# A change to a kernel

A Trainium2 kernel in raw Bass. Each change is traced through the code before it is run; then its result is given, and at the end why.

## The inputs

From the reference program:

~~~python
D_MODEL = 1024
BATCH = 1
SEQ = 512
DEPTH = 1
GRID_W = 64
CTX_LEN = 256
SSD_EXPAND = 2
D_INNER = SSD_EXPAND * D_MODEL
SSD_HEADDIM = 64
SSD_HEADS = D_INNER // SSD_HEADDIM
SSD_GROUPS = 4
SSD_STATE = 128
SSD_CONV = 5
SSD_CHUNK = 128
D_BC = SSD_GROUPS * SSD_STATE
D_XBC = D_INNER + 2 * D_BC
POOL_WINDOWS = (2, 4, 8, 16)
POOL_WIDTH = D_MODEL
POOL_GROUPS = len(POOL_WINDOWS)
POOL_GROUP_DIM = POOL_WIDTH // POOL_GROUPS
IN_SPLITS = (D_INNER, D_INNER + D_XBC, D_INNER + D_XBC + 2 * SSD_HEADS,
             D_INNER + D_XBC + 2 * SSD_HEADS + POOL_WIDTH)
IN_COLS = IN_SPLITS[-1] + 2 * D_MODEL
MOE_GROUPS = 4
MOE_EXPERTS_PER_GROUP = 8
MOE_EXPERTS = MOE_GROUPS * MOE_EXPERTS_PER_GROUP
MOE_TOP_K = 2
D_EXPERT = 512
MOE_BLOCK = 256
DEEPNORM_ALPHA = (2.0 * DEPTH) ** 0.25
DEEPNORM_BETA = (8.0 * DEPTH) ** -0.25
NORM_EPS = 1e-5
HEAD_DIM = 64
ATTN_HEADS = 8
ATTN_WIDTH = ATTN_HEADS * HEAD_DIM
ROPE_DIM = HEAD_DIM // 4
ROPE_THETA = 500000.0
HG_HEADS = 4
def setup_inputs(seed=0):
    out = dict(first_inputs(seed))
    for name, value in second_inputs(seed + 1).items():
        if name != "x":
            out[name + "_2"] = value
    return out
def setup_inputs(seed=0):
    import zlib
    import numpy as np
    out = dict(_drawn_inputs(seed))
    spreads = {}
    factors = {'ctx': 3.192,
     'conv_b': 4.468,
     'd_skip': 3.529,
     'b_router_group': 4.961,
     'b_router_expert': 6.749,
     'ffn1_norm_2': 5.463,
     'mix_norm_2': 3.493,
     'q_norm_2': 8.0,
     'k_norm_2': 8.0,
     'hg_out_norm_2': 7.486,
     'ffn2_norm_2': 7.761}
    for name, (base, spread) in spreads.items():
        noise = np.random.default_rng([zlib.crc32(name.encode()), seed]).standard_normal(out[name].shape)
        drawn = base * np.exp(spread * noise) if base else spread * noise
        out[name] = __import__('jax').numpy.asarray(drawn.astype(out[name].dtype))
    for name, factor in factors.items():
        out[name] = (out[name] * factor).astype(out[name].dtype)
    return out
~~~

## The kernel

This version passes the check below. Parts that the changes do not touch are left out, as marked.

~~~python
from contextlib import ExitStack
import numpy as np
import concourse.bass as bass
from concourse import mybir
F32 = mybir.dt.float32
FR = mybir.dt.float32r
I32 = mybir.dt.int32
U32 = mybir.dt.uint32
ALU = mybir.AluOpType
ACT = mybir.ActivationFunctionType
AX = mybir.AxisListType
ALPHA = 2.0 ** 0.25
# ... lines 13 to 61 left out
    def next(self, key=None):
        self.n += self.step
        if key is not None:
            self.at[key] = self.n
        return self.sem, self.step
    def mark(self, key):
        self.at[key] = self.n
    def when(self, key):
        return self.sem, self.counted.get(key, 1)
# ... lines 71 to 75 left out
    def wait_ge(self, sem, value):
        if value > self.passed.get(sem.name, 0):
            self.e.wait_ge(sem, value)
            self.passed[sem.name] = value
class Banks:
# ... lines 81 to 84 left out
    def take(self, pe, key):
        i, signal, done = self.free.pop(0)
        if signal is not None:
            pe.wait_ge(*signal.when(done))
        self.of[key] = i
        return self.banks[i]
    def give(self, key, signal, done):
        self.free.append((self.of[key], signal, done))
# ... lines 93 to 117 left out
        self.slot, self.before, self.half, self.half_before = [], [], [], []
        self.taken, self.done, self.lends, self.backs = {}, {}, [], []
# ... lines 120 to 168 left out
        self.pe_out, self.dve_out, self.act_out = pe_out, dve_out, act_out
# ... lines 170 to 172 left out
        self.n, self.key, self.hi, self.lo = n, key, hi, lo
class Weights:
    def __init__(self, nc, I, source, slots, halves, events, loads, w_hi, w_lo, pe_out):
        self.nc, self.I, self.source, self.slots, self.halves = nc, I, source, slots, halves
        self.loads, self.w_hi, self.w_lo, self.pe_out = loads, w_hi, w_lo, pe_out
# ... lines 178 to 182 left out
    def take(self, pe, *key, kind="split"):
        n = self.n
        self.n += 1
        self.events.append(("take", key, kind))
        slot, half = (self.plan.slot[n], self.plan.half[n]) if self.plan.keys else (0, 0)
        shape = resolve(self.I, key).shape
        w = shape[1] * shape[2]
        if kind == "raw":
            pe.wait_ge(*self.loads[slot].when(n))
            return Tile(n, key, self.raw(slot, shape), None)
        pe.wait_ge(*(self.w_hi if kind == "whole" else self.w_lo).when(n))
        return Tile(n, key, *(self.halves[:, half, j, 0:w].rearrange("p (a b) -> p a b", a=shape[1]) for j in range(2)))
    def done(self, tile):
        self.events.append(("done", tile.key, None))
        self.pe_out.mark(("used", tile.n))
# ... lines 198 to 238 left out
    def hi(self, act, *key, taken=False, itself=False):
        while self.hi_made < (self.upto(key) if itself else self.end(key, taken)):
            n = self.hi_made
            self.hi_made += 1
            if self.plan.keys[n][1] == "raw":
                continue
            hi, _lo, raw = self.views(n)
            act.wait_ge(*self.loads[self.plan.slot[n]].when(n))
            if self.plan.half_before[n] is not None:
                act.wait_ge(*self.pe_out.when(("used", self.plan.half_before[n])))
            self.nc.scalar.activation(hi, raw, ACT.Copy).then_inc(*self.w_hi.next(n))
    def lo(self, dve, *key, taken=False, itself=False):
        while self.lo_made < (self.upto(key) if itself else self.end(key, taken)):
            n = self.lo_made
            self.lo_made += 1
            if self.plan.keys[n][1] != "split":
                continue
            hi, lo, raw = self.views(n)
            dve.wait_ge(*self.w_hi.when(n))
            self.nc.vector.tensor_tensor(lo, raw, hi.bitcast(F32), ALU.subtract).then_inc(*self.w_lo.next(n))
def build(nc, I, outT, counted):
# ... lines 260 to 263 left out
    with ctx:
        def sem(name):
            return ctx.enter_context(nc.semaphore(name))
        def signal(name, step=1):
            made[name] = Signal(sem(name), counted.get(name, {}), step)
            return made[name]
        psum = Banks([ctx.enter_context(nc.psum_tensor(f"bank{i}", [128, 512], F32)) for i in range(8)],
                     counted.get("banks", {}))
        pe, dve, act, pool, sp = (Engine(e) for e in (nc.tensor, nc.vector, nc.scalar, nc.gpsimd, nc.sync))
        pe_out, dve_out, act_out, pool_out = (signal(n) for n in ("pe_out", "dve_out", "act_out", "pool_out"))
        w_hi, w_lo = signal("w_hi"), signal("w_lo")
        w_load = [signal(f"w_load{i}", 16) for i in range(NRAW)]
        w_early = [signal(f"w_early{i}", 16) for i in range(NMORE)]
        w_more = [signal(f"w_more{i}", 16) for i in range(NMORE)]
        params_in, consts_in, x_again, ctx_in = (signal(n, 16) for n in ("params_in", "consts_in", "x_again", "ctx_in"))
        sel_in = signal("sel_in", 16)
        x_in = [signal(f"x_in{i}", 16) for i in range(2)]
        spilled = [signal(f"spilled{i}", 16) for i in range(2)]
        z_in = [signal(f"z_in{i}", 16) for i in range(2)]
        yz_out = [signal(f"yz_out{i}", 16) for i in range(2)]
# ... lines 284 to 289 stand in the diff
        base = nc.sbuf_base - 4 * WORDS
        at = [0]
        def place(name, shape, dt=F32, off=None):
# ... lines 293 to 295 left out
            o_ = at[0] if off is None else off
            w = (w + 7) // 8 * 8
            if off is None:
# ... lines 299 to 301 left out
        cur = [0]
        def here(name, shape, dt=F32):
            w = 1
            for x in shape[1:]:
                w *= x
            t_ = place(name, shape, dt, off=cur[0])
            cur[0] += (w + 7) // 8 * 8
            return t_
        def phase(start):
            cur[0] = start
# ... lines 312 to 314 left out
        YZD = nc.dram_tensor("yz_scratch", (16, 128, 512), F32, kind="Internal").ap()
# ... lines 316 to 332 left out
        RA = place("RA", [128, 512])
        TMP = [place(f"tmp{i}", [128, 512]) for i in range(6)]
# ... lines 335 to 376 left out
        assert cur[0] <= W0 + 4096 + 8192
# ... lines 378 to 382 left out
        ZB = [SQ2, RA]
        phase(W1)
        ACC = here("ACC", [128, 8, 512])
        AT = cur[0]
        YL_ = here("YL_", [128, 8, 512], FR)
        YH = here("YH", [128, 8, 512], FR)
        phase(W0)
        UU = [[here(f"U{i}{p}", [128, 4, 256], FR) for p in "hl"] for i in range(2)]
        phase(AT)
# ... lines 392 to 400 stand in the diff
        rt = here("rt", [128, 4900])
        LGT = here("LGT", [36, 512])
        assert cur[0] <= AT + 8192
        phase(W1)
        XG = [here(f"XG{i}", [128, 1024]) for i in range(2)]
        XGh = [here(f"XGh{i}", [128, 8, 128], FR) for i in range(2)]
        XGl = [here(f"XGl{i}", [128, 8, 128], FR) for i in range(2)]
        YO = [here(f"YO{i}", [128, 1024]) for i in range(2)]
        GT = [here(f"GT{i}", [128, 512]) for i in range(2)]
        GTh = [here(f"GTh{i}", [128, 4, 128], FR) for i in range(2)]
        GTl = [here(f"GTl{i}", [128, 4, 128], FR) for i in range(2)]
        more = here("more", [128, NMORE, 1024])
        phase(W1)
        YI = here("YI", [128, 4, 2, 1024])
        phase(W1)
        FAh = here("FAh", [128, 11, 512], FR)
        FAl = here("FAl", [128, 11, 512], FR)
        phase(W1)
# ... lines 419 to 496 left out
        ring = Weights(nc, I, lambda k: resolve(I, k),
                       [raw[:, i, :] for i in range(NRAW)] + [early[:, i, :] for i in range(NMORE)]
                       + [more[:, i, :] for i in range(NMORE)], HLB, counted.get("tiles", []),
                       w_load + w_early + w_more, w_hi, w_lo, pe_out)
        def prod(bank, parts, start=True, stop=True, ready=None):
            n = len(parts)
            for i, (ah, al, bh, bl) in enumerate(parts):
                if ready:
                    pe.wait_ge(*ready[i])
                mm(bank, ah, bh, start=(start and i == 0), stop=False)
                mm(bank, ah, bl, start=False, stop=False)
                ins = mm(bank, al, bh, start=False, stop=(stop and i == n - 1))
            return ins
        def feature(bank, w, xh, xl, k0=0, n=8, **kw):
            return prod(bank, [(w.hi[:, k, :], w.lo[:, k, :], xh[:, k0 + k, :], xl[:, k0 + k, :]) for k in range(n)],
                        **kw)
# ... lines 513 to 542 left out
        def pe_first(q, half):
            ks = range(4 * half, 4 * half + 4)
# ... lines 545 to 587 left out
        def pe_fill():
            for name in ("wz", "wg"):
                for q in range(FIRST if name == "wz" else 0, 16):
                    w = ring.take(pe, name, q)
                    bank = psum.take(pe, (name, q))
                    for half in range(2):
                        ks = range(4 * half, 4 * half + 4)
# ... lines 595 to 613 left out
        def pe_turn(key, srcs, signal, ready=None):
            bank = psum.take(pe, key)
            if ready:
                pe.wait_ge(*ready)
# ... lines 618 to 643 left out
        def pe_scan(gap):
            w = ring.take(pe, "wdt", 0)
            bank, bank2 = psum.take(pe, "dt"), psum.take(pe, "dtc")
            prod(bank[0:64, :], [(w.hi[:, k, :], w.lo[:, k, :], HTh[:, k, :], HTl[:, k, :]) for k in range(8)],
                 ready=[dve_out.when(("ht", k)) for k in range(8)]).then_inc(*pe_out.next("dt"))
            psum.give("dt", act_out, "dt")
            prod(bank2[0:64, 0:256], [(w.hi[:, k, :], w.lo[:, k, :], HCh[:, k, :], HCl[:, k, :]) for k in range(8)],
                 ready=[dve_out.when(("hc", k)) for k in range(8)]).then_inc(*pe_out.next("dtc"))
# ... lines 652 to 694 left out
            for g in range(4):
                made = []
                for kind, xc in ORDER[g]:
# ... lines 698 to 700 left out
                    feature(bank[:, :], w, HTh, HTl).then_inc(*pe_out.next(("conv", xc)))
                    psum.give(("conv", xc), act_out, ("in", xc))
                    if kind != "c":
                        bank = psum.take(pe, ("convc", xc))
                        pe.wait_ge(*dve_out.when(("hc", 7)))
                        feature(bank[:, 0:256], w, HCh, HCl).then_inc(*pe_out.next(("convc", xc)))
# ... lines 707 to 727 left out
                for d in range(2):
                    bank = psum.take(pe, ("state", g, d))
                    pe.wait_ge(*dve_out.when(("xcw", g, d)))
                    pe.wait_ge(*dve_out.when(("turnc", 16 + g)))
# ... lines 732 to 735 left out
                for step in range(4):
# ... lines 737 to 756 left out
                    for d in range(2):
                        psum.give(("off", g, step, d), dve_out, ("tq", g, step, d))
# ... lines 759 to 775 left out
            return gating
        def pe_rms(name):
            bank = psum.take(pe, ("square", name))
# ... lines 779 to 792 stand in the diff
                    psum.give(("wa", n, c), dve_out if n else act_out, ("wa", n, c))
                if n == 0:
                    for _g in gating:
                        pass
                    bank = psum.take(pe, "yzsum")
# ... lines 798 to 803 stand in the diff
                    U = UU[g % 2]
                    ws = [ring.take(pe, "pm", g, a, kind="whole") for a in range(2)]
                    for j in range(2):
                        bank = psum.take(pe, ("pm", g, j))
# ... lines 808 to 812 left out
                                ins = mm(bank[:, a:b], U[p][:, i, cols(j)], ws[i // 2].hi[:, i % 2, a:b], start=first_,
                                         stop=(i == 3 and p == 1))
                        ins.then_inc(*pe_out.next(("pm", g, j)))
# ... lines 816 to 821 stand in the diff
                    if g % 2 == 0:
                        pw = ring.take(pe, "pw", 2 * g)
                    for m in range(2):
                        bank = psum.take(pe, ("pw", g, m))
                        kk = 2 * (g % 2)
                        pe.wait_ge(*dve_out.when(("pm", g, 1)))
                        prod(bank[:, :], [(pw.hi[:, kk + k, cols(m)], pw.lo[:, kk + k, cols(m)], D[0][:, k, :],
                                           D[1][:, k, :]) for k in range(2)]).then_inc(*pe_out.next(("pw", g, m)))
# ... lines 830 to 847 stand in the diff
                    raw_wr = ring.take(pe, "wr", 1, kind="raw")
                    bank = psum.take(pe, "gw")
                    pe.wait_ge(*dve_out.when("hgb"))
# ... lines 851 to 855 left out
                elif c == 1:
                    bank = psum.take(pe, ("shift", 1))
                    pe.wait_ge(*dve_out.when(("wo", 0)))
                    mm(bank[:, :], K("o128"), XT[:, 0, :], start=True, stop=True).then_inc(*pe_out.next(("shift", 1)))
                elif c == 6:
# ... lines 861 to 993 left out
        def pe_ffn(name, w1, w3, w2):
            for half in range(2):
                for f in range(11):
                    for w_ in (w1, w3):
                        w = ring.take(pe, w_, 11 * half + f)
                        bank = psum.take(pe, (w_, half, f))
                        feature(bank[:, :], w, HTh, HTl, ready=[dve_out.when((name, k)) for k in range(8)]).then_inc(
# ... lines 1001 to 1006 left out
                for c in range(8):
# ... lines 1008 to 1013 left out
                    feature(bank[:, :], w, FAh, FAl, k0=8, n=3, start=False,
                            ready=[dve_out.when(("fa", name, half, f)) for f in range(8, 11)]).then_inc(
# ... lines 1016 to 1020 left out
        def pe_qk():
            for n in range(10):
                if n < 8:
                    w = ring.take(pe, "w2in", n)
                    bank = psum.take(pe, ("qk", n))
                    feature(bank[:, :], w, HTh, HTl, ready=[dve_out.when(("nm", k)) for k in range(8)]).then_inc(
# ... lines 1027 to 1122 left out
        def pe_mix():
# ... lines 1124 to 1169 left out
            for c in range(8):
                w = ring.take(pe, "wo2", c)
                bank = psum.take(pe, ("wo2", c))
                feature(bank[:, :], w, MXh, MXl, ready=[dve_out.when(("mx", k)) for k in range(8)]).then_inc(
# ... lines 1174 to 1176 left out
        def act_modulation(blocks):
            for b in blocks:
# ... lines 1179 to 1181 left out
                activation(TMP[0][:, 0:256], psum[("mrow", b)][:, 0:256], ACT.Copy).then_inc(*act_out.next(("mrow", b)))
        def act_modulation_later():
            for b in range(4, 12):
                for a in range(4):
                    if a == 3:
                        act.wait_ge(*pe_out.when(("mrow", b, 3)))
                        activation(MROW[:, 0:256], psum[("mrow", b)][:, 0:256], ACT.Copy).then_inc(
# ... lines 1189 to 1191 left out
        def spill(i, key, dst, w):
            act.wait_ge(*pe_out.when(key))
            act.wait_ge(*spilled[i].now())
            activation(FB[i][:, 0:w], psum[key][:, 0:w], ACT.Copy).then_inc(*act_out.next(key))
# ... lines 1196 to 1214 left out
        def act_gate(g):
            def load(j):
                q = 4 * g + j
                act.wait_ge(*spilled[q % 2].when(("wz", q)))
                if q > 1:
                    act.wait_ge(*dve_out.when(("yz", q - 2)))
                nc.scalar.dma_start(ZB[j % 2][:, :], ZD[q]).then_inc(*z_in[j % 2].next(q))
            def store(j):
                q = 4 * g + j
                act.wait_ge(*pool_out.when(("sq", q)))
                activation(YZT[j % 2][:, :], YZT[j % 2][:, :], ACT.Copy, scale=C("ssd_g", q)).then_inc(
                    *act_out.next(("yzs", q)))
                act.wait_ge(*act_out.now())
                nc.scalar.dma_start(YZD[q], YZT[j % 2][:, :]).then_inc(*yz_out[j % 2].next(q))
# ... lines 1229 to 1244 left out
        def act_start():
# ... lines 1246 to 1254 left out
            def rows(ks):
                for k in ks:
                    act.wait_ge(*dve_out.when(("xm", k)))
                    activation(HTh[:, k, :], XT[:, k, :], ACT.Copy).then_inc(*act_out.next(("ht", k)))
# ... lines 1259 to 1269 left out
            for k in range(8):
                act.wait_ge(*dve_out.when(("cm", k)))
                activation(HCh[:, k, :], CTX[:, k, :], ACT.Copy).then_inc(*act_out.next(("hc", k)))
# ... lines 1273 to 1276 left out
        def act_scan(gap):
            ring.hi(act, "wdt", 0)
            act.wait_ge(*pe_out.when("dt"))
            activation(CA[0][0:64, 0:512], psum["dt"][0:64, :], ACT.Copy).then_inc(*act_out.next("dt"))
            act.wait_ge(*pe_out.when("dtc"))
            activation(CA[0][0:64, 512:768], psum["dtc"][0:64, 0:256], ACT.Copy).then_inc(*act_out.next("dtc"))
# ... lines 1283 to 1304 left out
            activation(ats[:, :], psum["ats"][:, :], ACT.Copy).then_inc(*act_out.next("ats"))
            for i in range(2):
                p = slice(64 * i, 64 * i + 64)
                activation(oneh[p, :, 0], km[p, KM["ident"] + 64 * i:KM["ident"] + 64 * i + 64], ACT.Copy).then_inc(
                    *act_out.next("oneh"))
            def place_chunk(g, kind, xc):
# ... lines 1311 to 1319 left out
                activation(dst, psum[("turn", xc)][:, :].rearrange("p (t n) -> p t n", t=4), ACT.Copy).then_inc(
# ... lines 1321 to 1323 left out
            for g in range(4):
                made = []
                for kind, xc in ORDER[g]:
# ... lines 1327 to 1332 left out
                    activation(CB[i][:, 2:514], psum[("conv", xc)][:, :], ACT.Copy).then_inc(*act_out.next(("in", xc)))
                    n = 512
                    if kind != "c":
                        n = 770
                        act.wait_ge(*pe_out.when(("convc", xc)))
                        activation(CB[i][:, 516:772], psum[("convc", xc)][:, 0:256], ACT.Copy).then_inc(
# ... lines 1339 to 1350 left out
                activation(CBT[:, :], psum[("cb", g)][:, :], ACT.Copy).then_inc(*act_out.next(("cb", g)))
# ... lines 1352 to 1356 left out
                for d in range(2):
                    act.wait_ge(*pe_out.when(("state", g, d)))
                    activation(ST[d][:, :], psum[("state", g, d)][:, :], ACT.Copy).then_inc(
                        *act_out.next(("state", g, d)))
                for step in range(4):
                    if step == 3:
# ... lines 1363 to 1379 stand in the diff
            act.wait_ge(*pool_out.when(("scanned", 3)))
            for s in spilled:
                act.wait_ge(*s.now())
            def u_hi(g):
                for m in range(2):
                    i = FETCH[("u", g, m)]
                    act.wait_ge(*fetched[i].when(("u", g, m)))
                    if g > 1:
                        act.wait_ge(*pe_out.when(("pm", g - 2, 1)))
# ... lines 1389 to 1402 stand in the diff
                        act.wait_ge(*pe_out.when(("wa", 0, c)))
# ... lines 1404 to 1429 stand in the diff
                if s_:
                    g = s_ - 1
                    if g % 2 == 0:
                        ring.hi(act, "pw", 2 * g, taken=True)
                    for m in range(2):
                        k = 2 * g + m
                        act.wait_ge(*dve_out.when(("pw", g, m)))
                        activation(YPh[:, k, :], TMP[4 + m][:, :], ACT.Copy).then_inc(*act_out.next(("yp", k)))
                    if g % 2:
                        ring.hi(act, "pw", 2 * g - 2)
            for c in range(8):
                for half, name in enumerate(("ga", "gp")):
                    i = FETCH[(name, c)]
                    act.wait_ge(*fetched[i].when((name, c)))
# ... lines 1444 to 1453 stand in the diff
                for k in ((), (0, 1))[c] if c < 2 else (c,):
                    act.wait_ge(*dve_out.when(("centred", 1, k)))
                    activation(HTh[:, k, :], XT[:, k, :], ACT.Copy, scale=hg_[:, k:k + 1]).then_inc(
# ... lines 1457 to 1460 left out
            act_logs()
            act.wait_ge(*pe_out.when(("mean", 1)))
            activation(TMP[1][:, :], psum[("mean", 1)][:, :], ACT.Copy).then_inc(*act_out.next(("mu", 1)))
# ... lines 1464 to 1466 left out
            activation(LGT[:, :], TMP[1][0:36, :], ACT.Copy, scale=gw[0:36, 0:1]).then_inc(*act_out.next("lgm"))
            act.wait_ge(*dve_out.when(("var", 1)))
            act_rsqrt((1,), RA[:, :], TMP[5][:, :], "eps5")
        def act_router():
# ... lines 1471 to 1477 left out
            for i in range(4):
                for q in range(2):
                    act.wait_ge(*pe_out.when(("hr", i, q)))
                    activation(HR[:, i, cols(4 * q, 4)].rearrange("p (t n) -> p t n", t=4),
                               psum[("hr", i, q)][:, :].rearrange("p (t n) -> p t n", t=4), ACT.Copy).then_inc(
# ... lines 1483 to 1493 left out
        def act_experts(ring, psum, S, blocks):
            def turn_in(j):
                i = j % 2
                for q in range(2):
# ... lines 1498 to 1500 left out
                    activation(XGh[i][:, 4 * q:4 * q + 4, :],
                               psum[("xg", j, q)][:, :].rearrange("p (k n) -> p k n", k=4), ACT.Copy).then_inc(
                        *S.act_out.next(("xg", j, q)))
            def last(j):
# ... lines 1505 to 1510 left out
                for n in range(2):
                    activation(YO[i][:, cols(4 * n, 4)], psum[("yo", j, n)][:, :], ACT.Copy).then_inc(
                        *S.act_out.next(("yo", j, n)))
            turn_in(0)
            for j, (b, e) in enumerate(blocks):
# ... lines 1516 to 1530 left out
                activation(GTh[i][:, :, :], psum[("gt", j)][:, :].rearrange("p (k n) -> p k n", k=4),
                           ACT.Copy).then_inc(*S.act_out.next(("gt", j)))
            last(len(blocks) - 1)
        def act_combine():
# ... lines 1535 to 1538 left out
            def weigh(h, i):
                act.wait_ge(*y_in[4 * h + i].when("y"))
                for k in range(2):
                    y = YI[:, i, k, cols(4 * h, 4)]
                    activation(y, y, ACT.Copy, scale=wk[:, i, k:k + 1]).then_inc(*act_out.next(("yw", h, i)))
# ... lines 1544 to 1561 left out
            activation(TMP[4][:, :], psum[("mean", 2)][:, :], ACT.Copy).then_inc(*act_out.next(("mu", 2)))
# ... lines 1563 to 1579 left out
        def act_scaled(name, k, done):
            act.wait_ge(*dve_out.when(done))
            activation(HTh[:, k, :], XT[:, k, :], ACT.Copy, scale=C(name, k)).then_inc(*act_out.next((name, k)))
# ... lines 1583 to 1589 left out
        def act_ffn(name, w1, w3, w2, after):
            for half in range(2):
                for f in range(11):
# ... lines 1593 to 1601 left out
                    activation(FAh[:, f, :], TMP[f % 2][:, :], ACT.Copy).then_inc(*act_out.next(("fa", name, half, f)))
# ... lines 1603 to 1607 left out
        def act_qk():
            for n in range(10):
                if n < 8:
# ... lines 1611 to 1613 left out
                    if n == 1:
                        act.wait_ge(*pe_out.when("rtok"))
                        activation(rtok, psum["rtok"][:, 0:8], ACT.Copy).then_inc(*act_out.next("rtok"))
# ... lines 1617 to 1716 left out
        def rest(out, whole, hi, key):
            tensor_tensor(out, whole, hi.bitcast(F32), ALU.subtract).then_inc(*dve_out.next(key))
# ... lines 1719 to 1814 left out
        def dve_scan(gap):
# ... lines 1816 to 1867 left out
            def place_chunk(g, kind, xc):
# ... lines 1869 to 1872 left out
                dve.wait_ge(*pe_out.when(("turnc", xc)))
                dst = XC[:, :, cols(xc - 4 * g)] if kind == "x" else Bc[:, :, :]
                nc.vector.tensor_copy(dst, psum[("turnc", xc)][:, 0:256].rearrange("p (t n) -> p t n", t=2)).then_inc(
# ... lines 1876 to 1885 left out
            for g in range(4):
                made = []
                for kind, xc in ORDER[g]:
# ... lines 1889 to 1894 left out
                    elif m > 2:
                        had, before = chunks[m - 3]
                        if had != "c":
                            dve.wait_ge(*pe_out.when(("turnc", before)))
# ... lines 1899 to 1948 left out
                for step in range(4):
                    cs_ = (step, 3 - step)
                    if step < 3:
# ... lines 1952 to 1956 left out
                        for d in range(2):
                            dve.wait_ge(*pe_out.when(("off", g, step, d)))
# ... lines 1959 to 1968 left out
                    for d in range(2):
                        dve.wait_ge(*pe_out.when(("off", g, step, d)))
                        if step:
                            dve.wait_ge(*pool_out.when(("y", g, step - 1, d)))
                        tensor_tensor(r8(TQ[d][:, :]), r8(psum[("off", g, step, d)][:, :]),
# ... lines 1974 to 1977 left out
                for h in range(8):
                    e = E4[h % 2][0][:, :]
                    dve.wait_ge(*act_out.when(("dec", g, h)))
                    tensor_tensor(e, e, CBT[:, :], ALU.mult).then_inc(*dve_out.next(("e", g, h)))
                    if h < 7:
# ... lines 1983 to 1994 stand in the diff
            for s in spilled:
                dve.wait_ge(*s.when("all"))
            def u_lo(g):
                for m in range(2):
                    i = FETCH[("u", g, m)]
                    dve.wait_ge(*act_out.when(("u", g, m)))
# ... lines 2001 to 2015 stand in the diff
                    tensor_tensor(ACC[:, c, :], psum[("wa", 1, c)][:, :], ACC[:, c, :], ALU.add).then_inc(
                        *dve_out.next(("wa", 1, c)))
# ... lines 2018 to 2020 left out
                    pass
            dve.wait_ge(*pe_out.when(("wa", 1, 7)))
# ... lines 2023 to 2032 stand in the diff
                if s_:
                    g = s_ - 1
                    if g % 2 == 0:
                        ring.lo(dve, "pw", 2 * g, taken=True)
                    for m in range(2):
                        k = 2 * g + m
                        dve.wait_ge(*pe_out.when(("pw", g, m)))
                        dve.wait_ge(*counts_in.when("rc"))
                        if k > 1:
                            dve.wait_ge(*dve_out.when(("yp", k - 2)))
                        scalar_tensor_tensor(out=TMP[4 + m][:, :], in0=psum[("pw", g, m)][:, :],
                                             scalar=C("pool_scale", k), in1=RC[:, g, :], op0=ALU.mult,
                                             op1=ALU.mult).then_inc(*dve_out.next(("pw", g, m)))
                    for m in range(2):
                        k = 2 * g + m
                        dve.wait_ge(*act_out.when(("yp", k)))
                        rest(YPl[:, k, :], TMP[4 + m][:, :], YPh[:, k, :], ("yp", k))
                    if g % 2:
                        ring.lo(dve, "pw", 2 * g - 2)
            for c in range(8):
                ring.lo(dve, "wb", c)
                i = FETCH[("gp", c)]
                dve.wait_ge(*pe_out.when(("wb", c)))
                dve.wait_ge(*act_out.when(("gp", c)))
                tensor_tensor(TMP[i][:, :], TMP[i][:, :], psum[("wb", c)][:, :], ALU.mult).then_inc(
                    *dve_out.next(("wb", c)))
# ... lines 2059 to 2068 stand in the diff
            dve.wait_ge(*dve_out.when("mod"))
            tensor_tensor(hg_, C("ln1_g", 0, 8), mod[:, 32:40, 0], ALU.mult).then_inc(*dve_out.next())
            tensor_tensor(hb_, C("ln1_b", 0, 8), mod[:, 32:40, 0], ALU.mult).then_inc(*dve_out.next())
# ... lines 2072 to 2075 left out
            for c in range(8):
                if c < 7:
                    ring.lo(dve, "wo", c)
                dve.wait_ge(*pe_out.when(("wo", c)))
                dve.wait_ge(*dve_out.now())
                scalar_tensor_tensor(out=XT[:, c, :], in0=psum[("wo", c)][:, :], scalar=mod[:, 16 + c, 0:1],
                                     in1=XT[:, c, :], op0=ALU.mult, op1=ALU.add).then_inc(*dve_out.next(("wo", c)))
# ... lines 2083 to 2108 left out
            moved(1)
            dve.wait_ge(*act_out.when(("rs", 1)))
            dve.wait_ge(*dve_out.when("lgm"))
# ... lines 2112 to 2117 stand in the diff
            tensor_tensor(XT[:, k, :], XT[:, k, :], TMP[1][:, :], ALU.subtract).then_inc(*dve_out.next(("moved", 1, k)))
        def dve_router():
            def own():
# ... lines 2121 to 2176 left out
            for k in range(9):
                if k < 8 and k > 3:
                    moved(k)
                if k:
                    dve.wait_ge(*dve_out.when(("moved", 1, k - 1)))
                    tensor_tensor(XT[:, k - 1, :], XT[:, k - 1, :], RA[:, :], ALU.mult).then_inc(
# ... lines 2183 to 2527 left out
        def pool_gate(g):
            for j in range(4):
                q = 4 * g + j
                yield
                pool.wait_ge(*dve_out.when(("yz", q)))
# ... lines 2533 to 2537 left out
        def pool_scan():
            pool.wait_ge(*dve_out.when("sq0"))
            gating = iter(())
            for g in range(4):
# ... lines 2542 to 2553 left out
                for step in range(4):
                    for d in range(2):
                        c = (step, 3 - step)[d]
                        pool.wait_ge(*dve_out.when(("y0", g)))
                        pool.wait_ge(*dve_out.when(("tq", g, step, d)))
# ... lines 2559 to 2570 stand in the diff
                i = n % 4
                if n > 3:
                    last = fetches[n - 4]
                    if last[0] == "yz":
                        pool.wait_ge(*dve_out.when(("yh", last[1] // 8, last[1] % 8)))
                    elif last[0] == "u":
                        pool.wait_ge(*dve_out.when(last))
                    elif last[0] == "ga":
                        pool.wait_ge(*pool_out.when(("gam", last[1])))
                    else:
                        pool.wait_ge(*dve_out.when(("mgd", last[1])))
# ... lines 2582 to 2584 left out
                nc.gpsimd.dma_start(v, src).then_inc(*fetched[i].next(key))
# ... lines 2586 to 2589 left out
            pool.wait_ge(*dve_out.when(("scanned", 3)))
            for s in spilled:
                pool.wait_ge(*s.when("all"))
# ... lines 2593 to 2600 stand in the diff
                    if n == 0:
                        next(gating, None)
                        continue
                    pool.wait_ge(*dve_out.when(("wa", 1, c)))
                    pool.wait_ge(*act_out.when(("rs", "yz")))
                    nc.gpsimd.tensor_tensor(ACC[:, c, :], ACC[:, c, :], RA[:, :], ALU.mult).then_inc(
# ... lines 2607 to 2613 left out
            pool.wait_ge(*pe_out.when(("pm", 3, 1)))
            nc.gpsimd.dma_start(XT[:, :, :], I["xT"]).then_inc(*x_again.next("x"))
            for c in range(8):
# ... lines 2617 to 2620 left out
                nc.gpsimd.tensor_tensor(ACC[:, c, :], ACC[:, c, :], TMP[FETCH[("ga", c)]][:, :], ALU.mult).then_inc(
# ... lines 2622 to 2841 left out
def _constants():
# ... lines 2843 to 2889 left out
    pm = np.zeros((4, 512, 512), f)
# ... lines 2891 to 2898 left out
        pm[g] = (within - count[:, None] * np.eye(512, dtype=f)).T
        rc[:, g] = f(1) / count
    pm = pm.reshape(4, 4, 128, 512).transpose(0, 2, 1, 3)
# ... lines 2902 to 2948 left out
~~~

## The check

Each version is built for the chip and then run in the instruction-level simulator with its race detector on. The run must end, and the outputs must be finite and agree with the reference within bounds. A version can fail by a data race, a semaphore race, a deadlock, NaN or inf, wrong values, a read of memory that it has not written, or a refusal by the build. The simulator fills memory that was never written with NaN and refuses most reads of bytes that still belong to an earlier tile. The race detector takes semaphore waits and drains, with what follows from them, as order. Queue order serves between TensorE's matmuls and transposes, except in the row-tile case below; on another engine it does not order a compute instruction's write after an earlier compute instruction's read, whatever the distance. It also counts as data races, when nothing orders them, two engines on one PSUM bank and 32-partition quadrant, reads included; two matmuls from different row tiles of one tiling mode into one bank and quadrant; and two Pool instructions in which different Q7 cores both read or both write the same 16 partitions, the cores being counted from each operand's start partition. A wait on an engine's compute instruction covers its earlier compute instructions. Most reads of SBUF or PSUM bytes last written under another tensor's name are refused, padding included.

## Change 1, to the kernel above

~~~diff
--- before.py
+++ after.py
@@ -284,6 +284,7 @@
         fetched = [signal(f"fetched{i}", 16) for i in range(4)]
         h2_out, tables_in, scattered, result_out = (signal(n, 16) for n in ("h2_out", "tables_in", "scattered", "result_out"))
         counts_in = signal("counts_in", 16)
+        yz_in = [signal(f"yz_in{i}", 16) for i in range(6)]
         gathered = [signal(f"gathered{i}", 16) for i in range(2)]
         y_in = [signal(f"y_in{i}", 16) for i in range(8)]
         arena = ctx.enter_context(nc.sbuf_tensor("arena", [128, WORDS], F32))
@@ -392,9 +393,19 @@
         YPh = here("YPh", [128, 8, 512], FR)
         YPl = here("YPl", [128, 8, 512], FR)
         DD = [[here(f"D{i}{p}", [128, 2, 512], FR) for p in "hl"] for i in range(2)]
+        EARLY_YZ, SPARE = 6, 3
+        phase(AT + 8192)
+        YZB = [here(f"YZB{i}", [128, 512]) for i in range(EARLY_YZ)]
+        phase(AT + 8192)
+        YHs = here("YHs", [128, SPARE, 512], FR)
+        YLs = here("YLs", [128, SPARE, 512], FR)
+        phase(AT + 8192)
+        MGs = here("MGs", [128, 4, 2, 512], FR)
         phase(AT)
-        MGh = here("MGh", [128, 8, 512], FR)
-        MGl = here("MGl", [128, 8, 512], FR)
+        MGt = here("MGt", [128, 4, 2, 512], FR)
+        MG = [(MGs if k < 4 else MGt)[:, k % 4, :, :] for k in range(8)]
+        phase(AT)
+        cur[0] += 8192
         HF = here("HF", [128, 8, 512])
         phase(W1 + 2048)
         HR = here("HR", [128, 4, 1024])
@@ -779,14 +790,16 @@
             pe.wait_ge(*pool_out.when(("sumsq", name, 7)))
             mm(bank[:, :], K("o1024"), SQ[:, :], start=True, stop=True).then_inc(*pe_out.next(("square", name)))
             psum.give(("square", name), act_out, ("ln", name))
+        def yz_rows(n, k):
+            return (YHs[:, k, :], YLs[:, k, :]) if n and k < SPARE else (YH[:, k, :], YL_[:, k, :])
         def pe_branches(gating):
             pe_out.mark("scan")
             for n in range(2):
                 for c in range(8):
                     w = ring.take(pe, "wa", c, 1024 * n)
                     bank = psum.take(pe, ("wa", n, c))
-                    feature(bank[:, :], w, YH, YL_, ready=[dve_out.when(("yh", n, k)) for k in range(8)]).then_inc(
-                        *pe_out.next(("wa", n, c)))
+                    prod(bank[:, :], [(w.hi[:, k, :], w.lo[:, k, :], *yz_rows(n, k)) for k in range(8)],
+                         ready=[dve_out.when(("yh", n, k)) for k in range(8)]).then_inc(*pe_out.next(("wa", n, c)))
                     ring.done(w)
                     if n == 0:
                         next(gating, None)
@@ -798,6 +811,9 @@
                     pe.wait_ge(*pool_out.when(("sq", 15)))
                     mm(bank[:, :], K("o2048"), SQ[:, :], start=True, stop=True).then_inc(*pe_out.next("yzsum"))
                     psum.give("yzsum", act_out, ("ln", "yz"))
+            def wb(bank, w, ks):
+                return prod(bank[:, :], [(w.hi[:, k, :], w.lo[:, k, :], YPh[:, k, :], YPl[:, k, :]) for k in ks],
+                            start=(ks[0] == 0), stop=(ks[-1] == 7), ready=[dve_out.when(("yp", k)) for k in ks])
             for s_ in range(5):
                 if s_ < 4:
                     g = s_
@@ -816,6 +832,10 @@
                         psum.give(("pm", g, j), dve_out, ("pm", g, j))
                     ring.done(ws[0])
                     ring.done(ws[1])
+                if s_ == 4:
+                    wb0 = ring.take(pe, "wb", 0)
+                    bank0 = psum.take(pe, ("wb", 0))
+                    wb(bank0, wb0, range(4))
                 if s_:
                     g = s_ - 1
                     D = DD[g % 2]
@@ -830,18 +850,25 @@
                         psum.give(("pw", g, m), dve_out, ("pw", g, m))
                     if g % 2:
                         ring.done(pw)
-            for c in range(8):
+            wb1 = ring.take(pe, "wb", 1)
+            bank1 = psum.take(pe, ("wb", 1))
+            wb(bank0, wb0, range(4, 6))
+            wb(bank1, wb1, range(6))
+            for c, w, bank in ((0, wb0, bank0), (1, wb1, bank1)):
+                wb(bank, w, range(6, 8)).then_inc(*pe_out.next(("wb", c)))
+                ring.done(w)
+                psum.give(("wb", c), dve_out, ("wb", c))
+            for c in range(2, 8):
                 w = ring.take(pe, "wb", c)
                 bank = psum.take(pe, ("wb", c))
-                feature(bank[:, :], w, YPh, YPl, ready=[dve_out.when(("yp", k)) for k in range(8)]).then_inc(
-                    *pe_out.next(("wb", c)))
+                wb(bank, w, range(8)).then_inc(*pe_out.next(("wb", c)))
                 ring.done(w)
                 psum.give(("wb", c), dve_out, ("wb", c))
             for c in range(8):
                 w = ring.take(pe, "wo", c)
                 bank = psum.take(pe, ("wo", c))
-                feature(bank[:, :], w, MGh, MGl, ready=[dve_out.when(("mg", k)) for k in range(8)]).then_inc(
-                    *pe_out.next(("wo", c)))
+                prod(bank[:, :], [(w.hi[:, k, :], w.lo[:, k, :], MG[k][:, 0, :], MG[k][:, 1, :]) for k in range(8)],
+                     ready=[dve_out.when(("mg", k)) for k in range(8)]).then_inc(*pe_out.next(("wo", c)))
                 ring.done(w)
                 psum.give(("wo", c), dve_out, ("wo", c))
                 if c == 0:
@@ -1363,17 +1390,33 @@
                         act_decayed(g, 0)
                     gap(1, True)
                 for h in range(8):
+                    if g == 3 and h in (3, 5, 7):
+                        act_yz(h // 2 - 1)
                     if h < 7:
                         act_decayed(g, h + 1)
                     gap(1, True)
                 gating = act_gate(g)
             return gating
+        def act_yz(q):
+            n, k = divmod(q, 8)
+            if q < EARLY_YZ:
+                act.wait_ge(*yz_in[q].when(q))
+            else:
+                act.wait_ge(*fetched[FETCH[("yz", q)]].when(("yz", q)))
+            if n and k < SPARE:
+                act.wait_ge(*dve_out.when(("yh", 0, EARLY_YZ - 1)))
+            elif n:
+                act.wait_ge(*pe_out.when(("wa", 0, 7)))
+            activation(yz_rows(n, k)[0], yz_from(q), ACT.Copy).then_inc(*act_out.next(("yh", n, k)))
         def act_logs():
             nc.scalar.preload_act_table_set("natural_log_exp_and_others")
         def act_rsqrt(key, out, bank, eps):
             activation(out, bank, ACT.Ln, bias=K(eps, 1)).then_inc(*act_out.next(("ln", *key)))
             act.wait_ge(*act_out.now())
             activation(out, out, ACT.Exp, scale=-0.5).then_inc(*act_out.next(("rs", *key)))
+        def act_merged(k):
+            act.wait_ge(*dve_out.when(("mgd", k)))
+            activation(MG[k][:, 0, :], ACC[:, k, :], ACT.Copy).then_inc(*act_out.next(("mg", k)))
         def act_branches(gating):
             act.wait_ge(*pe_out.when("scan"))
             act.wait_ge(*dve_out.when(("scanned", 3)))
@@ -1389,14 +1432,13 @@
                     activation(UU[g % 2][0][:, 2 * m:2 * m + 2, :], TMP[i][:, :].rearrange("p (a b) -> p a b", a=2),
                                ACT.Copy).then_inc(*act_out.next(("u", g, m)))
             for n in range(2):
+                for k in range(3, 8):
+                    act_yz(8 * n + k)
                 if n:
+                    act_logs()
                     act.wait_ge(*pe_out.when("yzsum"))
-                for k in range(8):
-                    i = FETCH[("yz", 8 * n + k)]
-                    act.wait_ge(*fetched[i].when(("yz", 8 * n + k)))
-                    if n:
-                        act.wait_ge(*pe_out.when(("wa", 0, 7)))
-                    activation(YH[:, k, :], TMP[i][:, :], ACT.Copy).then_inc(*act_out.next(("yh", n, k)))
+                    act.wait_ge(*dve_out.when(("yz", 15)))
+                    act_rsqrt(("yz",), RA[:, :], psum["yzsum"][:, :], "eps5")
                 for c in range(8):
                     ring.hi(act, "wa", c, 1024 * n)
                     if n == 0:
@@ -1404,26 +1446,24 @@
                         activation(ACC[:, c, :], psum[("wa", 0, c)][:, :], ACT.Copy).then_inc(
                             *act_out.next(("wa", 0, c)))
                         next(gating, None)
+                        if 1 < c < 2 + SPARE:
+                            act_yz(8 + c - 2)
                     elif c in (3, 5):
                         u_hi(c // 5)
                 if n == 0:
                     for _g in gating:
                         pass
-                    act_logs()
-                    act.wait_ge(*pe_out.when("yzsum"))
-                    act.wait_ge(*dve_out.when(("yz", 15)))
-                    act_rsqrt(("yz",), RA[:, :], psum["yzsum"][:, :], "eps5")
             act.wait_ge(*pe_out.when(("wa", 1, 7)))
             for s_ in range(5):
                 if s_ < 4:
                     g = s_
-                    ring.hi(act, "pm", g, 1, taken=True)
                     for j in range(2):
                         act.wait_ge(*pe_out.when(("pm", g, j)))
                         if g > 1:
                             act.wait_ge(*pe_out.when(("pw", g - 2, 1)))
                         activation(DD[g % 2][0][:, j, :], psum[("pm", g, j)][:, :], ACT.Copy).then_inc(
                             *act_out.next(("pm", g, j)))
+                    ring.hi(act, "pm", g, 1, taken=True)
                     ring.hi(act, "pm", g, 1)
                     if g < 2:
                         u_hi(g + 2)
@@ -1444,10 +1484,12 @@
                     activation(TMP[i][:, :], TMP[i][:, :], ACT.Sigmoid, bias=C("b_gate", 8 * half + c)).then_inc(
                         *act_out.next((name, c)))
                 ring.hi(act, "wb", c)
+                if c in range(1, 5):
+                    act.wait_ge(*pe_out.when(("pw", 3, 1)))
+                    act_merged(c - 1)
             act.wait_ge(*pe_out.when(("wb", 7)))
-            act.wait_ge(*dve_out.when(("mgd", 7)))
-            for k in range(8):
-                activation(MGh[:, k, :], ACC[:, k, :], ACT.Copy).then_inc(*act_out.next(("mg", k)))
+            for k in range(4, 8):
+                act_merged(k)
             for c in range(8):
                 if c < 7:
                     ring.hi(act, "wo", c)
@@ -1983,12 +2025,20 @@
                         dve_decayed(g, h + 1)
                     if h:
                         add_y(g, h - 1)
+                    if g == 3 and h in (3, 5, 7):
+                        dve.wait_ge(*pe_out.when(("off", 3, 3, 1)))
+                        dve_yz(h // 2 - 1)
                     gap(1, True)
                 add_y(g, 7)
                 dve_out.mark(("y", g))
                 dve_out.mark(("scanned", g))
                 gating = dve_gate(g)
             return gating
+        def dve_yz(q):
+            n, k = divmod(q, 8)
+            dve.wait_ge(*act_out.when(("yh", n, k)))
+            h, l = yz_rows(n, k)
+            rest(l, yz_from(q), h, ("yh", n, k))
         def dve_branches(gating):
             dve.wait_ge(*pe_out.when("scan"))
             dve.wait_ge(*pool_out.when(("scanned", 3)))
@@ -2001,15 +2051,14 @@
                     rest(UU[g % 2][1][:, 2 * m:2 * m + 2, :], TMP[i][:, :].rearrange("p (a b) -> p a b", a=2),
                          UU[g % 2][0][:, 2 * m:2 * m + 2, :], ("u", g, m))
             for n in range(2):
-                if n:
-                    dve.wait_ge(*pe_out.when("yzsum"))
-                for k in range(8):
-                    dve.wait_ge(*act_out.when(("yh", n, k)))
-                    rest(YL_[:, k, :], TMP[FETCH[("yz", 8 * n + k)]][:, :], YH[:, k, :], ("yh", n, k))
+                for k in range(3, 8):
+                    dve_yz(8 * n + k)
                 for c in range(8):
                     ring.lo(dve, "wa", c, 1024 * n)
                     if n == 0:
                         next(gating, None)
+                        if 1 < c < 2 + SPARE:
+                            dve_yz(8 + c - 2)
                         continue
                     dve.wait_ge(*pe_out.when(("wa", 1, c)))
                     dve.wait_ge(*act_out.when(("wa", 0, c)))
@@ -2023,10 +2072,10 @@
             for s_ in range(5):
                 if s_ < 4:
                     g = s_
-                    ring.lo(dve, "pm", g, 1, taken=True)
                     for j in range(2):
                         dve.wait_ge(*act_out.when(("pm", g, j)))
                         rest(DD[g % 2][1][:, j, :], psum[("pm", g, j)][:, :], DD[g % 2][0][:, j, :], ("pm", g, j))
+                    ring.lo(dve, "pm", g, 1, taken=True)
                     ring.lo(dve, "pm", g, 1)
                     if g < 2:
                         u_lo(g + 2)
@@ -2059,10 +2108,10 @@
                 dve.wait_ge(*dve_out.now())
                 dve.wait_ge(*pool_out.when(("gam", c)))
                 tensor_tensor(ACC[:, c, :], ACC[:, c, :], TMP[i][:, :], ALU.add).then_inc(*dve_out.next(("mgd", c)))
-            dve.wait_ge(*pe_out.when(("wb", 7)))
-            for k in range(8):
-                dve.wait_ge(*act_out.when(("mg", k)))
-                rest(MGl[:, k, :], ACC[:, k, :], MGh[:, k, :], ("mg", k))
+                if c in range(2, 6):
+                    dve_merged(c - 2)
+            for k in range(4, 8):
+                dve_merged(k)
             dve.wait_ge(*x_again.when("x"))
             for c in range(8):
                 tensor_scalar(XT[:, c, :], XT[:, c, :], ALPHA, None, ALU.mult).then_inc(*dve_out.next())
@@ -2112,6 +2161,9 @@
             tensor_tensor(LGT[:, :], LGT[:, :], RA[0:36, :], ALU.mult).then_inc(*dve_out.next("lgs"))
             for k in range(2, 4):
                 moved(k)
+        def dve_merged(k):
+            dve.wait_ge(*act_out.when(("mg", k)))
+            rest(MG[k][:, 1, :], ACC[:, k, :], MG[k][:, 0, :], ("mg", k))
         def moved(k):
             dve.wait_ge(*act_out.when(("mu", 1)))
             dve.wait_ge(*dve_out.when(("h2", k)))
@@ -2559,12 +2611,19 @@
                         pool.wait_ge(*pool_out.now())
                         nc.gpsimd.tensor_tensor(Y[:, c, :], Y[:, c, :], TQ[d][:, :], ALU.add).then_inc(
                             *pool_out.next(("y", g, step, d)))
+                if g == 3:
+                    pool.wait_ge(*pe_out.when(("turnc", 15)))
+                    for q in range(EARLY_YZ):
+                        pool.wait_ge(*yz_out[q % 2].when(q))
+                        nc.gpsimd.dma_start(YZB[q][:, :], YZD[q]).then_inc(*yz_in[q].next(q))
                 pool_out.mark(("scanned", g))
                 gating = pool_gate(g)
             return gating
-        fetches = ([("yz", q) for q in range(16)] + [("u", g, m) for g in range(4) for m in range(2)]
+        fetches = ([("yz", q) for q in range(EARLY_YZ, 16)] + [("u", g, m) for g in range(4) for m in range(2)]
                    + [(name, c) for c in range(8) for name in ("ga", "gp")])
         FETCH = {key: n % 4 for n, key in enumerate(fetches)}
+        def yz_from(q):
+            return (YZB[q] if q < EARLY_YZ else TMP[FETCH[("yz", q)]])[:, :]
         def pool_branches(gating):
             def fetch(key, src):
                 n = fetches.index(key)
@@ -2593,8 +2652,7 @@
             for n in range(2):
                 if n:
                     nc.gpsimd.dma_start(RC[:, :, :], I["rc"]).then_inc(*counts_in.next("rc"))
-                for k in range(8):
-                    q = 8 * n + k
+                for q in range(8 + SPARE, 16) if n else range(EARLY_YZ, 8 + SPARE):
                     pool.wait_ge(*yz_out[q % 2].when(q))
                     fetch(("yz", q), YZD[q])
                 for c in range(8):
~~~

### Trace

1. Hunks in order.
   - `yz_in`: six new DMA semaphores.
   - Layout: `YZB` (6x512 words), `YHs`/`YLs` (3x512 each) and `MGs` (4096) all start at AT+8192. `MGt` sits at AT. `cur` is then bumped to AT+8192 for `HF`.
   - PE: `yz_rows` operands for `wa`; `wb` 0 opened at `s_ == 4`; `wb` 1 opened next, both finished after the loop; `wo` reads `MG[k]`.
   - ACT: `act_yz` inside scan g=3; the `yzsum` block moved after the n=1 loads; `pm` `taken=True` conversion moved after the D copies; merges started at c=1..4.
   - DVE: the mirror of those; merges at c=2..5; waits on `yzsum` and on `wb` 7 removed.
   - Pool: six early fetches; `fetches` begins at q=6; fetch ranges 6..10 and 11..15.

2. Addresses, relative to AT. `YL_` is 0..4096 and `YH` 4096..8192. `YPh`/`YPl` have the same extents. `DD` is 4x1024 words, 8192..12288. `YZB` and `YHs`+`YLs` each end at 11264, `MGs` at 12288. Nothing exceeds the extent of `DD`, so no space is added. `HF` was at 8192 after two 4096-word tensors; the `cur[0] += 8192` line leaves it there.

3. Are the `YZB` bytes filled before they are read? Pool issues `dma_start(YZB[q][:, :], YZD[q])` after `yz_out[q % 2].when(q)`, each on its own semaphore, and ACT waits `yz_in[q].when(q)`. q=0..5 come from gates 0 and 1, which are stored before g=3 ends. One semaphore per in-flight DMA is what the Trainium skill's DMA page asks for. `yz_out` waits are on old values, each q having a later wait in the passing schedule too. Filled.

4. When do early writes begin? Pool reaches these DMAs after step 3, where it waited `("tq", g, step, d)`, and DVE's tq waited `("off", 3, 3, d)`. It also waits `turnc` 15. ACT's writes of `YH[0..2]` at h=3,5,7 (q = h//2-1 = 0,1,2) follow `yz_in`, so they inherit all that. DVE's `YL_` writes follow ACT's. Whether a scan operand still used in the h loop, or `FB`, lies in those bytes is in the omitted layout lines; nothing printed shows an overlap.

5. Can `YHs`/`YLs` overwrite `YZB` too soon? `YHs[k]` covers `YZB[k]`, `YLs[k]` covers `YZB[3+k]`. ACT waits `dve_out.when(("yh", 0, EARLY_YZ - 1))`; DVE's op on q=5 waited ACT's copy of q=5, and both engines' earlier instructions are covered. DVE's `YLs` write waits ACT's new `("yh", 1, k)`. Closed.

6. Fetch ring. q=6..9 take TMP slots 0..3. q=10 (n=4, slot 0) waits `("yh", 0, 6)`. For n=1, q=12 waits `("yh", 1, 0)`, produced at c=2 of n=0. q=15 (slot 1) waits `("yh", 1, 3)`, made from q=11. q=8..10 need stores from gate 2, generated before gate 3 replaces it. q=11 is gate 2, q=12..15 gate 3, drained by ACT in n=0 before its n=1 waits. u(0,0) is index 10, slot 2, and waits q=12. No cycle.

7. ACT at n=0, c=2 waits `wa` (0,2), then copies q=8. DVE at c=2 waits that copy only after `ring.lo` for c=2, so PE has its weight. For k>=3 in n=1 ACT waits `wa` (0,7), so PE has finished `YH`/`YL_`; DVE follows ACT. That replaces DVE's removed `yzsum` wait for `YL_`. PE reads rows 0..2 of n=1 from the spare tensors after `("yh", 1, k)`.

8. Moved `yzsum`. `RA` is also `ZB[1]`; the `("yz", 15)` wait is kept before the rsqrt. If the `yzsum` bank is reused by `wa` (1,7), PE waits for `ln yz`, which ACT issues before its n=1 c loop and which depends only on earlier work. Pool's ACC multiply still waits `("rs", "yz")`. No loop.

9. Moved `pm` conversion: does PE starve at `pm`? PE holds `pw` 0 while taking two `pm` tiles, so there are at least three halves. Takes run pm00 pm01 | pm10 pm11 pw0 | pm20 pm21 | pm30 pm31 pw4 wb0 | wb1. The previous stage's `ring.hi(act, "pm", g, 1)` without `taken` appears to reach tiles whose half is free once that tile is done. After pm01 all are free; after pm11, with pw0 held, two remain. For g=0, `wa` (1,7) frees them. The exact rule of `end` is omitted; the names and calls fit this.

10. `wb` 0 at `s_ == 4` precedes `pw` (3,m), while ACT and DVE wait on `pw` (3,m) before their `ring.hi/lo("wb", 0)`. Is that a deadlock? At `s_ == 3`, with pm31 done and only pw4 held, at least two halves are free, enough for wb0 and wb1. The conversion after pm (3,1), on both engines, reaches wb0 by step 9's rule. Then `yp` 0..3 exist from `s_` 1 and 2. wb1 is needed before wb0 completes; its half was freed before that, so `ring.lo(dve, "wb", 0)` at the latest covers it before DVE waits `("wb", 0)`. It closes under that rule.

11. Accumulation. bank0 gets k 0..3, 4..5, 6..7 with `start` only at k=0; bank1 gets 0..5 then 6..7. The PSUM page ties `first_mm` clearing to one bank and quadrants, and the intervening groups are in other banks. `ready` indexes match each range. Values are unchanged.

12. Merge. `MGs` lies on `DD`: ACT waits `pe_out.when(("pw", 3, 1))`, the last reader of `DD`; DVE's reads of D fed that. `MGt` lies on `YPh` and is written only after `("wb", 7)`. DVE writes follow `("mg", k)`.
   Progress: ACT c=1 waits mgd 0, which DVE makes at c=0 from PE and gp 0. ACT c=2 fetches gp 2 behind mgd 0, then waits mgd 1. DVE c=2 needs gp 2, then merges 0, whose ACT half was at c=1. DVE c=5 merges 3, copied at ACT c=4. The tail covers 4..7. No cycle.

13. `DD` over `YHs`/`YLs`: ACT and DVE wait `("wa", 1, 7)` before stage 0. `HF` now lies on `MGs`, where before it was disjoint. Its writers are in omitted lines; the printed normalisation `XT * RA` comes after `rs` 1, which needs the statistics of all chunks and hence `wo` 7. A writer of `HF` inside the `wo` loop would race, but none is printed.

14. Operands remain SBUF with unchanged dtypes and 512-word rows, and matmul sources are still FR. `YHs` and `MG` names are written before PE reads them.

15. No printed line yields a fault. The riskiest new accesses are the early writes into scan memory, closed as far as visible by `turnc` 15 plus the tq chain, and wb0's early take, closed by the look-ahead conversion after pm (3,1). What remains is hidden layout and `HF`. The forecast is a pass.

Verdict before the run: it passes the check (chance of passing: 75 in 100).

### Result

The version passed the check. It also gave the right result on a Trainium2 chip.

## Why change 1 passed

A near version deadlocked:

~~~text
DeadlockException: Deadlock detected!
simulate(): machine quiescent with 12 timeline(s) still parked — deadlock:
  Core 0: PL waits for DVE, DVE waits for ACT, ACT waits for PL.
  The program has branches, so an instruction said to be still to come may never run.
  Core 0: PL is stuck at I-7752 (EventSemaphore, just before kernel.py:2586): dve_out (Sem101) is 525 and must be >= 527. DVE I-7405 (TensorTensor, kernel.py:1760) would add 1, but DVE is stuck at it; 896 more instructions would add to it.
[cut]
~~~

From that version to this one:

~~~diff
--- before.py
+++ after.py
@@ -2653,5 +2653,5 @@
                 if n:
                     nc.gpsimd.dma_start(RC[:, :, :], I["rc"]).then_inc(*counts_in.next("rc"))
-                for q in range(8 * n if n else EARLY_YZ, 8 * n + 8):
+                for q in range(8 + SPARE, 16) if n else range(EARLY_YZ, 8 + SPARE):
                     pool.wait_ge(*yz_out[q % 2].when(q))
                     fetch(("yz", q), YZD[q])
~~~

The riskiest spot is the row copy moved into the first `wa` loop. At n=0, c=2, ACT calls `act_yz(8 + c - 2)`, which waits for the fetch of q=8, and DVE's `dve_yz` of that row waits for ACT. In the same loop Pool runs `next(gating, None)`. Its gate waits for `dve_out.when(("yz", q))`, and DVE makes those rows in order on the same queue, the last two (`yz` 14 and 15) behind its copy.

The near version fetched only q=6 and 7 before Pool's c loop, and q=8 came after it. Pool then waits for DVE's gate row, DVE for ACT's `("yh", 1, 0)`, and ACT for Pool's fetch. The message gives that ring: PL waits for DVE, with `dve_out` 525 needing 527. DVE is stuck at I-7405, a TensorTensor that is likely the `rest` subtract, and ACT waits for PL.

The passing line is `range(EARLY_YZ, 8 + SPARE)`. It issues q=6..10 before the c loop, covering the three spare rows 8, 9 and 10. These fetches add no new cycle. q=8 and 9 take unused slots 2 and 3. q=10 reuses slot 0 after `("yh", 0, 6)`, which DVE makes before its own c loop. The rule comes from the code and the message: a queue must issue a fetch before its own wait on work that needs it.

The trace in hindsight. The forecast was right. Step 6 came nearest: its indices, slots and waits for q=6..15 recount correctly. It closed with "No cycle" without placing Pool's `next(gating, None)` after the q=8..10 fetches, which is the order that decides the case; step 7 followed only PE, ACT and DVE.

Step 12 is false in "ACT c=2 fetches gp 2": Pool issues that fetch with `nc.gpsimd.dma_start`, and ACT waits for it.

Steps 9 and 10 rested on the omitted rule of `end` and a guessed count of halves. Steps 4 and 13 rested on left-out layout and `HF` writers. The pass settles in the simulator that no deadlock or race arises there, but not the exact number of halves.

To carry over. When a consumer is moved into an earlier loop, check that the queue issuing its fetch does so before any wait of its own, such as a generator step, on work queued behind that consumer.
